# A change to a kernel

A Trainium2 kernel in raw Bass. Each change is traced through the code before it is run; then its result is given, and at the end why.

## The inputs

From the reference program:

~~~python
D_MODEL = 1024
BATCH = 1
SEQ = 256
DEPTH = 1
N_HEADS_ATTN = 8
HEAD_DIM = 64
D_ATTN = N_HEADS_ATTN * HEAD_DIM
Q_BLOCK = 128
D_SSM = D_MODEL // 2
SSM_GROUP = 16
N_SSM_GROUPS = D_SSM // SSM_GROUP
SSM_STATE = 64
DT_MIN = 1e-3
DT_MAX = 1e-1
N_EXPERT_GROUPS = 4
EXPERTS_PER_GROUP = 8
N_EXPERTS = N_EXPERT_GROUPS * EXPERTS_PER_GROUP
TOP_K = 2
D_EXPERT = D_MODEL // 4
D_IN_PROJ = 3 * D_ATTN + N_HEADS_ATTN + D_SSM + 2 * D_MODEL
EPS = 1e-6
NEG_INF = -1e30
DEPTH_2 = 2
N_MIXERS = 2
MEM_LEN = 256
MEM_HEADS = 4
MEM_WIDTH = MEM_HEADS * HEAD_DIM
MIX_WIDTH = D_MODEL - MEM_WIDTH
CONV_WIDTH = 31
MOBA_HEADS = MIX_WIDTH // HEAD_DIM
MOBA_BLOCK = 256
MOBA_TOPK = 3
Q_CHUNK = 64
N_GROUPS = 4
EXPERT_TOPK = 2
D_EXPERT_2 = 512
LN_EPS = 1e-5
DEEPNORM_ALPHA = (2 * DEPTH_2) ** 0.25
DEEPNORM_BETA = (8 * DEPTH_2) ** -0.25
N_CONV_LAYERS = (DEPTH_2 + 1) // 2
N_MOBA_LAYERS = DEPTH_2 // 2
_drawn_inputs = setup_inputs
def setup_inputs(seed=0):
    out = dict(first_inputs(seed))
    for name, value in second_inputs(seed + 1).items():
        if name != "x":
            out[name + "_2"] = value
    return out
def setup_inputs(seed=0):
    import zlib
    import numpy as np
    out = dict(_drawn_inputs(seed))
    spreads = {}
    factors = {'norm_mix_g': 3.116,
     'q_norm_g': 8.0,
     'k_norm_g': 5.363,
     'ssm_A_re': 64.0,
     'ssm_B_re': 3.074,
     'ssm_C_re': 2.871,
     'b_router_group': 12.714,
     'b_router_expert': 14.719,
     'conv_dw_b_2': 5.36,
     'conv_ln_g_2': 74.06,
     'conv_ln_b_2': 71.112,
     'b_rg_2': 7.703,
     'b_re_2': 21.683,
     'norm_ffn_g': 3.304}
    for name, (base, spread) in spreads.items():
        noise = np.random.default_rng([zlib.crc32(name.encode()), seed]).standard_normal(out[name].shape)
        drawn = base * np.exp(spread * noise) if base else spread * noise
        out[name] = __import__('jax').numpy.asarray(drawn.astype(out[name].dtype))
    for name, factor in factors.items():
        out[name] = (out[name] * factor).astype(out[name].dtype)
    return out
~~~

## The kernel

This version passes the check below. Parts that the changes do not touch are left out, as marked.

~~~python
from contextlib import ExitStack
import numpy as np
import concourse.bass as bass
from concourse import mybir
ALU = mybir.AluOpType
ACT = mybir.ActivationFunctionType
AX = mybir.AxisListType
F32 = mybir.dt.float32
I32 = mybir.dt.int32
P = 128
D = 1024
KD = D // P
T = 256
TH = T // P
HD = 64
NE, NG, EPG = 32, 4, 8
NR = NG + NE
TOP_K = 2
GROUP = {"e1": 4, "e2": 2, "e3": 2}
CAPS = {e: P // x for e, x in GROUP.items()}
STEPS = {e: NE // x for e, x in GROUP.items()}
# ... lines 22 to 28 stand in the diff
LEVELS = 7
TAPS = 31
MIX = 768
MT = MIX // P
# ... lines 33 to 35 left out
SLOT = 4096
NSLOT = 6
# ... lines 38 to 52 left out
NVEC = _n
# ... lines 54 to 58 left out
FIRST_LOADS = {"e1": (0, 1, 2, 3, 4, 5, 6, 7, 8, 9, 10, 11), "e2": (3, 4, 5, 0, 2, 1), "e3": (1, 2, 3, 4, 0, 5)}
def build(nc, ins, out):
    ctx = ExitStack()
    with ctx:
        _build(ctx, nc, ins, out)
def _build(ctx, nc, ins, out):
    def sb(name, shape, dt=F32):
        return ctx.enter_context(nc.sbuf_tensor(name, shape, dt))
    sems = {}
    def flag(name):
        if name not in sems:
# ... lines 70 to 75 stand in the diff
    ones_row = sb("ones", [P, 2 * P])
    ones = ones_row[:, 0:P]
    before = sb("before", [P, P])
    upto = sb("upto", [P, TH, T])
    mask = sb("mask", [P, TH, T])
    col_id = sb("col_id", [P, NIDS])
    vec = sb("vec", [P, NVEC])
    rows = sb("rows", [P, 2, D])
    head_sel = rows[:, 0, :].rearrange("p (h t) -> p h t", h=8)
    nF = sb("nF", [P, T])
    mem_k = sb("mem_k", [P, 2, T])
    mem_v = sb("mem_v", [P, TH, 256])
    wr = sb("wr", [P, KD, NR])
# ... lines 89 to 94 stand in the diff
        a = arena[:, off:off + n]
        if len(dims) == 1:
            return a
        names = "abcd"[:len(dims)]
        return a.rearrange(f"p ({' '.join(names)}) -> p {' '.join(names)}",
                           **{c: d for c, d in zip(names[:-1], dims[:-1])})
    V = lambda name: vec[:, VEC[name][0]:VEC[name][1]]
    gates = at(0, 16, T)
    h_tok = at(0, TH, D)
    qk_tok = at(2048, TH, 1024)
    zs = at(4096, 2, 4, HALF_T)
    tmp = at(5120, 2, 4, HALF_T)
    mixedT = at(4096, KD, T)
    ws = at(6144, 2, 2, 4, HALF_T)
    y_ssm = at(6144, NQ, T)
    v_tok = at(8192, TH, 512)
    qz1 = at(9216, 8, T)
    kT1 = at(11264, 4, T)
    uT = at(12288, NQ, T)
# ... lines 114 to 121 stand in the diff
    hpad = at(2048, MT, PAD + T)
    conv = at(3840, MT, T)
    sq = at(5376, MT, T)
    stat = at(6912, 4, T)
    qz2 = at(8192, 4, T)
    yT = at(9216, KD, T)
# ... lines 128 to 132 left out
    xh = at(0, TH, D)
    S = at(2048, 2, TH, P)
    Sw = at(2560, 2, TH, P)
    SwT = at(3072, T)
    xg = at(3328, 2, KD, P)
    sg = at(5376, 512)
    hT = at(5888, 4, P)
    og = at(6400, D)
    hh = at(7424, 512)
# ... lines 142 to 147 stand in the diff
    memT = at(13312, KD, T)
    wf = sb("wf", [P, KD, 8])
    lf = sb("lf", [P, 2, TH, 8])
    e_tab = sb("e_tab", [P, LEVELS + 1, 2, NJ])
    ssm_s = sb("ssm_s", [P, 16, NJ])
# ... lines 153 to 170 left out
    square_junk = at(14336, D)
    def rt_at(off, *dims):
        return at(8144 + off, *dims)
    r_L, r_gd, r_ge = rt_at(0, TH, NR), rt_at(72, TH, NG), rt_at(80, TH, NG)
    r_geq, r_gc, r_goh, r_pen = (rt_at(88 + 8 * n, TH, NG) for n in range(4))
    r_gmax, r_gfirst, r_gs, r_gw, r_m1, r_m2, r_f1, r_f2, r_d21, r_p2, r_rd, r_w1, r_w2 = (
        rt_at(120 + 2 * n, TH) for n in range(13))
# ... lines 178 to 189 stand in the diff
    plan, uses = {}, [0] * 8
    def use(name, bank):
        plan[name] = (bank, uses[bank])
        uses[bank] += 1
# ... lines 194 to 203 left out
    def plan_turn(name, first=2):
# ... lines 205 to 272 left out
    def open_bank(pe, *name):
        b, m = plan[name]
        if m:
            pe.wait_ge(bank_free[b], m)
        return b
    def close_bank(ins, *name):
        ins.then_inc(bank_full[plan[name][0]], 1)
# ... lines 280 to 283 left out
    def read_out(ins, *name):
        ins.then_inc(bank_free[plan[name][0]], 1)
    def evacuated(eng, *name):
        b, m = plan[name]
        eng.wait_ge(bank_free[b], m + 1)
# ... lines 289 to 297 left out
    used = [flag(f"used{s}") for s in range(2 * NSLOT)]
# ... lines 299 to 301 left out
    for part, (names, width) in enumerate(zip(STREAM, (3, NSLOT, NSLOT))):
# ... lines 303 to 314 left out
    def load_chunk(sp, c):
# ... lines 316 to 318 left out
        else:
            for half in range(2):
                if prior[half]:
                    sp.wait_ge(used[2 * s + half], prior[half] + SEED)
        sp.dma_start(ring[:, s, :], ins["stream"][CHUNKS.index(c)]).then_inc(loaded[2 * s], 16)
    def chunk(pe, c, inner):
        s, before_, _ = where[c]
        pe.wait_ge(loaded[2 * s], 16 * (before_ + 1))
        return ring[:, s, :].rearrange("p (k n) -> p k n", n=inner)
    def moe_slots(e, u):
        if e == "e1":
            return [(hs, 2, u) for hs in (6, 7, 8, 9, 10, 11, 0, 1, 4, 5, 2, 3)]
        return [(2 * w, 2, u) for w in range(6)]
# ... lines 332 to 338 stand in the diff
        + ["x2_0", "x2"] + [f"glu_in{n}" for n in range(MT)] + ["conv_done", "conv_off0", "conv_off2", "conv_off4", "conv_var", "ln21_var"]
        + moe_steps("e2") + ["ln22_var", "x3_0", "x3", "ln31_var"] + moe_steps("e3") + ["ln32_var", "x_final0", "x_final"],
        "act": ["x_sq", "x_rms", "ssm_dt", "ssm_mag", "ssm_sin", "qk_rms", "f_ln", "x1_sq", "x1_rms", "e1_ge", "e1_p2"]
# ... lines 342 to 350 left out
    def after(eng, who, name):
        eng.wait_ge(finished[who], milestones[who].index(name) + 1)
# ... lines 353 to 364 left out
    OVF_VEC = {e: 2 * x + 7 for e, x in GROUP.items()}
# ... lines 366 to 369 left out
    def _(sp):
        sp.dma_start(x_sb[:, :, :], ins["x"].rearrange("(h p) d -> p h d", p=P)).then_inc(flag("x_loaded"), 16)
        sp.dma_start(vec[:, :], ins["vec"]).then_inc(small_sem, 16)
# ... lines 373 to 380 stand in the diff
        for part, e in enumerate(("e1", "e2", "e3")):
            if part == 0:
                full(sp, "y", NQ - 1)
            base = moe_used[e]
            X = GROUP[e]
            last = STEPS[e] // 2 - 1
            def load_group(u, step, i):
                for w, (hs, per, at_u) in enumerate(moe_slots(e, u)):
                    sp.wait_ge(used[hs], i * per + (base[hs] + at_u + SEED))
                    load_expert(w, hs, step)
            def load_expert(w, hs, step):
                expert = step * X + w % X
                sp.dma_start(moe_view(e, hs), ins[e + ("_gate", "_up", "_down")[w // X]][expert, :, :]).then_inc(loaded[hs], 16)
# ... lines 394 to 404 left out
            with sp.If(n > 0):
                with sp.Fori(0, n) as k:
                    for w, (hs, per, _) in enumerate(moe_slots(e, 0)):
                        expert = sp.value_load(ovf[0:1, bass.ds(k * X + (NOVF + w % X), 1)], min_val=0, max_val=NE - 1)
                        sp.wait_ge(used[hs], moe_used[e][hs] + STEPS[e] // 2 * per + SEED)
                        sp.wait_ge(flag(e + "_ovf_pe"), k * OVF_PE + (2, 2, 4)[w // X])
                        sp.dma_start(moe_view(e, hs), ins[e + ("_gate", "_up", "_down")[w // X]][expert, :, :]).then_inc(
                            flag(e + f"_ovf_loaded{w // X}"), 16)
                sp.wait_ge(flag("moe_sum_ready"), int(e[1]))
# ... lines 414 to 416 left out
        for th, name in enumerate(("x_final0", "x_final")):
            after(sp, "vec", name)
            sp.dma_start(out[th * P:(th + 1) * P, :], x_sb[:, th, :]).then_inc(flag("stored"), 16)
        sp.wait_ge(flag("stored"), 32)
    @block.gpsimd
    def _(po):
        made = flag("pool_made")
        n = [0]
        def step(ins_):
            n[0] += 1
            ins_.then_inc(made, 1)
            po.wait_ge(made, n[0])
        step(po.memset(ident[:, :], 0.0))
        step(po.affine_select(out=ident[:, :], in_=ident[:, :], compare_op=ALU.not_equal, fill=1.0, base=0,
                              pattern=[[-1, P]], channel_multiplier=1))
        finish(po, "pool", "ident")
        step(po.memset(ones_row[:, :], 1.0))
        step(po.memset(before[:, :], 1.0))
        step(po.affine_select(out=before[:, :], in_=before[:, :], compare_op=ALU.is_gt, fill=0.0, base=0,
                              pattern=[[1, P]], channel_multiplier=-1))
        step(po.memset(upto[:, :, :], 1.0))
        step(po.memset(mask[:, :, :], 0.0))
        for h in range(TH):
            step(po.affine_select(out=upto[:, h, :], in_=upto[:, h, :], compare_op=ALU.is_ge, fill=0.0,
                                  base=-P * h, pattern=[[1, T]], channel_multiplier=-1))
            step(po.affine_select(out=mask[:, h, :], in_=mask[:, h, :], compare_op=ALU.is_ge, fill=MASKED,
# ... lines 443 to 454 stand in the diff
        pw = powers
        step(po.memset(pw[:, 0, :, 0:1], 1.0))
        step(po.memset(pw[:, 1, :, 0:1], 0.0))
        scratch = at(6144, 2, NJ * HALF_T // 2)
        for k in range(LEVELS):
            Lk = 1 << k
            er = e_pow(k, 0).unsqueeze(2).broadcast_to([P, NJ, Lk])
            ei = e_pow(k, 1).unsqueeze(2).broadcast_to([P, NJ, Lk])
            t1 = scratch[:, 0, 0:NJ * Lk].rearrange("p (j t) -> p j t", j=NJ)
            t2 = scratch[:, 1, 0:NJ * Lk].rearrange("p (j t) -> p j t", j=NJ)
            pr, pi = pw[:, 0, :, 0:Lk], pw[:, 1, :, 0:Lk]
            step(po.tensor_tensor(t1, pr, er, ALU.mult))
            step(po.tensor_tensor(t2, pi, ei, ALU.mult))
# ... lines 468 to 473 left out
    def _(pe):
        mm = pe.matmul
# ... lines 476 to 500 left out
        def to_tok(w, c0, c1, name, th, lhs, k0=0, K=KD, start=True, stop=True, close=True):
# ... lines 502 to 561 left out
        def moe(e, tok):
            F = 2 if e == "e1" else 4
            FW = F * P
            X, CAP, OV = GROUP[e], CAPS[e], OVF_VEC[e]
# ... lines 566 to 580 left out
            b = open_bank(pe, e + "rank")
            after(pe, "vec", e + "_sel")
            mm(psum[:, b, 0:NE], before[:, :], sel[:, 0, :], start=True, stop=True)
            mm(psum[:, b, NE:2 * NE], ones[:, :], sel[:, 0, :], start=True, stop=False)
            mm(psum[:, b, NE:2 * NE], before[:, :], sel[:, 1, :], start=False, stop=True)
            mm(psum[:, b, 2 * NE:3 * NE], ones[:, :], sel[:, 0, :], start=True, stop=False)
            last = mm(psum[:, b, 2 * NE:3 * NE], ones[:, :], sel[:, 1, :], start=False, stop=True)
            close_bank(last, e + "rank")
            for b in range(4, 8):
                pe.wait_ge(bank_free[b], before_moe[e][b])
            def gather(par, half):
                for k in range(4):
                    for th in range(TH):
# ... lines 594 to 599 stand in the diff
            with pe.Fori(0, STEPS[e] // 2) as i:
                for u in range(2):
                    def c(k, per=1):
# ... lines 603 to 608 stand in the diff
                    moe_wait(pe, e, "xgA", c(1))
                    moe_wait(pe, e, "xgB", c(1))
                    for g in range(2):
                        if g == 0:
                            moe_wait(pe, e, "hT", c(0))
                        else:
                            moe_wait(pe, e, "SwT", c(0))
                        for x in range(X):
# ... lines 617 to 627 stand in the diff
                    moe_wait(pe, e, "h", c(1))
                    for f in range(F):
                        last = pe.transpose(psum[:, 5, f * P:(f + 1) * P], hh[:, f * P:(f + 1) * P], ident[:, :])
                    last.then_inc(flag("moe_T"), 1)
                    moe_wait(pe, e, "outB", c(0))
                    gather(1 - u, 1)
                    for th in range(TH):
                        last = pe.transpose(psum[:, 6, th * P:(th + 1) * P], Sw[:, u, th, :], ident[:, :])
                    last.then_inc(flag("moe_Sw"), 1)
                    moe_wait(pe, e, "hT", c(1))
                    for x in range(X):
                        arrived(2 * X + x)
                    wv = [views[2 * X + x].rearrange("p (k n) -> p k n", n=D) for x in range(X)]
# ... lines 641 to 651 stand in the diff
                    moe_wait(pe, e, "outA", c(1))
                    for half in range(2):
                        if half:
                            moe_wait(pe, e, "outB", c(1))
                        for th in range(TH):
                            last = mm(psum[:, 2 * th + half, :], SwT[:, th * P:(th + 1) * P], og[:, half * 512:(half + 1) * 512],
# ... lines 658 to 661 left out
            ovp, ovv = flag(e + "_ovf_pe"), flag(e + "_ovf_vec")
            after(pe, "vec", e + "_items")
            n = pe.value_load(ovf[0:1, 2 * NOVF:2 * NOVF + 1], min_val=0, max_val=ITEMS[e] // X)
            with pe.If(n > 0):
                with pe.Fori(0, n) as k_:
                    pe.wait_ge(ovv, k_ * OV + 2 * X)
# ... lines 668 to 675 left out
                    pe.wait_ge(ovv, k_ * OV + (2 * X + 3))
                    for g in range(2):
                        pe.wait_ge(flag(e + f"_ovf_loaded{g}"), k_ * (16 * X) + 16 * X)
                        wv = [moe_view(e, moe_slots(e, 0)[X * g + x][0]).rearrange("p (k n) -> p k n", k=KD) for x in range(X)]
# ... lines 680 to 684 left out
                    pe.wait_ge(ovv, k_ * OV + (2 * X + 4))
# ... lines 686 to 688 left out
                    pe.wait_ge(ovv, k_ * OV + (2 * X + 5))
                    pe.wait_ge(flag(e + "_ovf_loaded2"), k_ * (16 * X) + 16 * X)
                    wv = [moe_view(e, moe_slots(e, 0)[2 * X + x][0]).rearrange("p (k n) -> p k n", n=D) for x in range(X)]
# ... lines 692 to 697 left out
                    pe.wait_ge(ovv, k_ * OV + OV)
                    for half in range(2):
                        for th in range(TH):
                            last = mm(psum[:, 2 * th + half, :], SwT[:, th * P:(th + 1) * P], og[:, half * 512:(half + 1) * 512],
                                      start=False, stop=False, skip_group_check=True)
                    last.then_inc(ovp, 1)
                    pe.wait_ge(ovp, k_ * OVF_PE + 2 * OVF_PE)
# ... lines 705 to 707 left out
        after(pe, "vec", "h_tok")
        turn_to_T("hT", h_tok)
        wait_T("hT")
        w = chunk(pe, "u", 512)
# ... lines 712 to 733 stand in the diff
        def gate(n):
            w = chunk(pe, f"g{n // 2}", 512)
            to_T(w, (2 * (n % 2), 2 * (n % 2) + 1), ("gate", n), xT)
        def project(name):
# ... lines 738 to 744 stand in the diff
        project("q")
        project("k")
        ssm_in(1)
        ssm_out(0)
        pe.wait_ge(small_sem, 16 * NSMALL)
        b = open_bank(pe, "f")
        for th in range(TH):
            for k in range(KD):
                last = mm(psum[:, b, th * 8:(th + 1) * 8], xT[:, k, th * P:(th + 1) * P], wf[:, k, :],
                          start=(k == 0), stop=(k == KD - 1))
        close_bank(last, "f")
# ... lines 756 to 763 left out
        last = mm(psum[0:8, b, 128:128 + T], lf[:, 1, 1, :], upto[:, 1, :], start=False, stop=True)
# ... lines 765 to 773 left out
        for w_, c0 in (("qT", 0), ("kT", 512)):
# ... lines 775 to 796 left out
        pe.wait_ge(flag("gelu"), NQ)
# ... lines 798 to 934 left out
    def _(ac):
        act = ac.activation
        chain = flag("act_chain")
        n_chain = [0]
        def step(ins_):
            n_chain[0] += 1
            ins_.then_inc(chain, 1)
            ac.wait_ge(chain, n_chain[0])
        def copy_out(name, dst, src):
            read_out(act(dst, src, ACT.Copy), *name)
        def attention(name, heads, out_T):
            N = 2 * heads
            def width(n):
# ... lines 948 to 966 left out
        def moe(e):
            F = 2 if e == "e1" else 4
            FW = F * P
            X = GROUP[e]
            def gathered(par):
                act(xg[:, par, 0:4, :], psum[:, 4, :].rearrange("p (k c) -> p k c", k=4), ACT.Copy).then_inc(flag("moe_xgA"), 1)
# ... lines 973 to 979 left out
            if e != "e3":
                ac.dma_start(wr[:, :, :], ins["wr"][int(e[1])]).then_inc(flag("router_w"), 16)
            moe_wait(ac, e, "gathA", 1)
            gathered(0)
            with ac.Fori(0, STEPS[e] // 2) as i:
                for u in range(2):
# ... lines 986 to 988 left out
                    ac.wait_ge(used[hs], i * per + (moe_used[e][hs] + at_u + 1 + SEED))
                    act(sg[:, 0:FW], psum[:, 5, 0:FW], ACT.Silu).then_inc(flag("moe_silu"), 1)
# ... lines 991 to 993 left out
                    act(hT[:, 0:F, :], psum[:, 5, 0:FW].rearrange("p (f c) -> p f c", f=F), ACT.Copy).then_inc(flag("moe_hT"), 1)
# ... lines 995 to 998 left out
            with ac.If(n > 0):
                with ac.Fori(0, n) as k_:
                    ac.wait_ge(flag(e + "_ovf_pe"), k_ * OVF_PE + (OVF_PE + 2))
                    act(sg[:, 0:FW], psum[:, 5, 0:FW], ACT.Silu).then_inc(flag(e + "_ovf_silu"), 1)
# ... lines 1003 to 1031 left out
        step(act(f_e, f_abs, ACT.Exp, scale=-1.0))
        step(act(f_l, f_e, ACT.Ln, bias=1.0))
# ... lines 1034 to 1050 left out
        ac.dma_start(gain, ins["rows"][0:1, :].partition_broadcast(P)).then_inc(flag("gain_loaded"), 16)
# ... lines 1052 to 1054 left out
        ac.dma_start(mem_tok, ins["mem"].rearrange("(h p) d -> p h d", p=P)).then_inc(flag("mem_loaded"), 16)
# ... lines 1056 to 1063 left out
        def load_rows(a):
            for r in range(2):
                ac.dma_start(rows[:, r, :], ins["rows"][a + r:a + r + 1, :].partition_broadcast(P)).then_inc(flag(f"rows{a}"), 16)
# ... lines 1067 to 1126 left out
    def _(ve):
        chain = flag("vec_chain")
        n_chain = [0]
        tt, ts, stt = ve.tensor_tensor, ve.tensor_scalar, ve.scalar_tensor_tensor
        def step(ins_):
            n_chain[0] += 1
            ins_.then_inc(chain, 1)
            ve.wait_ge(chain, n_chain[0])
        def counted(ins_):
            n_chain[0] += 1
            ins_.then_inc(chain, 1)
            return n_chain[0]
        def tell(name):
            finish(ve, "vec", name)
        def over(a, *shape):
            while len(a.shape) < len(shape):
                a = a.unsqueeze(len(a.shape))
            return a.broadcast_to(list(shape))
        def rows_over(a, n):
            return a.unsqueeze(1).broadcast_to([P, n, a.shape[1]])
# ... lines 1147 to 1167 left out
        def attention(name, heads, op, scalar, causal):
# ... lines 1169 to 1173 left out
            for n in range(N + 2):
# ... lines 1175 to 1189 left out
                if n < N:
                    evacuated(ve, name, "score", n)
                    ve.tensor_reduce(nmax[:, buf(n):buf(n) + 1], dst, AX.X, ALU.max, negate=True).then_inc(flag("attn_logits"), 1)
                if m >= 0:
                    Wm = unit(m)[2]
                    ve.wait_ge(chain, inverted)
                    ts(P_buf[:, buf(m), 0:Wm], P_buf[:, buf(m), 0:Wm], precip[:, buf(m):buf(m) + 1], None, ALU.mult).then_inc(flag("attn_probs"), 1)
# ... lines 1197 to 1218 left out
        def layer_norm(name, a, results):
            for th in range(TH):
                n = counted(ve.bn_aggr(bn2[:, th, :], bn6[:, th, :, :]))
            ve.wait_ge(chain, n)
# ... lines 1223 to 1227 left out
            for th in range(TH):
                xh_ = x_sb[:, th, :]
                step(stt(out=xh_, in0=xh_, scalar=bn2[:, th, 0:1], in1=rows[:, 0, :], op0=ALU.subtract, op1=ALU.mult))
                step(stt(out=xh_, in0=xh_, scalar=ln_r[:, th:th + 1], in1=rows[:, 1, :], op0=ALU.mult, op1=ALU.add))
                tell(results[th])
        def rms_norm(name, dst, by=None, results=None):
            after(ve, "act", name + "_sq")
            step(ts(rms_r, rms_ms, 1.0 / D, 1e-6, ALU.mult, ALU.add))
            tell(name + "_ms")
            after(ve, "act", name + "_rms")
            step(ve.reciprocal(rms_r, rms_r))
            for th in range(TH):
                r_ = rms_r[:, th:th + 1]
                if by is None:
                    step(ts(dst[:, th, :], x_sb[:, th, :], r_, None, ALU.mult))
# ... lines 1243 to 1248 stand in the diff
            X, CAP, OV, EXTRA = GROUP[e], CAPS[e], OVF_VEC[e], PASSES[e]
            last = STEPS[e] // 2 - 1
            n_e = int(e[1]) - 1
            step(ve.memset(og[:, 0:512], 0.0))
            tell(e + "_zero")
            take_T(e + "xT")
            src = full(ve, e + "logits")[:, 0:TH * NR].rearrange("p (h n) -> p h n", h=TH)
            read_out(tt(r_L, src, rows_over(brow[:, 8 + n_e * NR:8 + (n_e + 1) * NR], TH), ALU.add), e + "logits")
            evacuated(ve, e + "logits")
            step(ve.tensor_reduce(r_gmax, r_L[:, :, 0:NG], AX.X, ALU.max))
            step(tt(r_gd, r_L[:, :, 0:NG], over(r_gmax, P, TH, NG), ALU.subtract))
            tell(e + "_gd")
            def first_max(x, top, eq, cand, first, onehot, n):
# ... lines 1262 to 1279 left out
            step(ve.tensor_reduce(r_gs, r_ge, AX.X, ALU.add))
            step(ve.reciprocal(r_gw, r_gs))
            after(ve, "act", e + "_p2")
            step(ts(r_rd, r_p2, 1.0, None, ALU.add))
# ... lines 1284 to 1286 left out
            step(ve.memset(wcomb, 0.0))
            step(ve.memset(rank, -1.0))
            step(tt(r_t, r_oh1, over(r_w1, P, TH, NE), ALU.mult))
            step(tt(r_cand, r_oh2, over(r_w2, P, TH, NE), ALU.mult))
            step(tt(wcomb[:, :, 0:NE], r_t, r_cand, ALU.add))
            src = full(ve, e + "rank")
# ... lines 1293 to 1299 stand in the diff
                tt(s4, ids, over(rank[:, :, bass.ds(j * X, X)], P, TH, X, CAP), ALU.is_equal).then_inc(flag("moe_S"), 1)
                moe_wait(ve, e, "S", j * 2 + 1)
                tt(sw4, s4, over(wcomb[:, :, bass.ds(j * X, X)], P, TH, X, CAP), ALU.mult).then_inc(flag("moe_S"), 1)
            def gathered(par):
                ve.tensor_copy(xg[:, par, 4:8, :], psum[:, 7, :].rearrange("p (k c) -> p k c", k=4)).then_inc(flag("moe_xgB"), 1)
# ... lines 1305 to 1307 left out
            def step_(u, n, i):
                one_hot(1 - u, n + 1)
                hs, per, at_u = moe_slots(e, u)[2 * X - 1]
                ve.wait_ge(used[hs], i * per + (moe_used[e][hs] + at_u + 1 + SEED))
                moe_wait(ve, e, "silu", n + 1)
                tt(hh[:, 0:FW], sg[:, 0:FW], psum[:, 6, 0:FW], ALU.mult).then_inc(flag("moe_h"), 1)
                moe_wait(ve, e, "gathB", n + 2)
                gathered(1 - u)
                moe_wait(ve, e, "Sw", n + 1)
                ve.tensor_copy(SwT[:, :], psum[:, 6, 0:T]).then_inc(flag("moe_SwT"), 1)
                hs, per, at_u = moe_slots(e, u)[3 * X - 1]
# ... lines 1319 to 1354 stand in the diff
                step_(1, i * 2 + 1, i)
                step_(0, i * 2 + 2, i + 1)
            step_(1, STEPS[e] - 1, last)
            ovp, ovv = flag(e + "_ovf_pe"), flag(e + "_ovf_vec")
            n = ve.value_load(ovf[0:1, 2 * NOVF:2 * NOVF + 1], min_val=0, max_val=ITEMS[e] // X)
            with ve.If(n > 0):
                moe_wait(ve, e, "scattered", STEPS[e])
# ... lines 1362 to 1371 stand in the diff
                    for half, b in enumerate((4, 7)):
                        ve.tensor_copy(xg[:, 0, 4 * half:4 * half + 4, :], psum[:, b, :].rearrange("p (k c) -> p k c", k=4)).then_inc(ovv, 1)
                    ve.tensor_copy(SwT[:, :], psum[:, 6, 0:T]).then_inc(ovv, 1)
                    ve.wait_ge(flag(e + "_ovf_silu"), k_ + 1)
                    tt(hh[:, 0:FW], sg[:, 0:FW], psum[:, 6, 0:FW], ALU.mult).then_inc(ovv, 1)
                    ve.wait_ge(ovp, k_ * OVF_PE + (OVF_PE + 3))
                    ve.tensor_copy(hT[:, 0:F, :], psum[:, 5, 0:FW].rearrange("p (f c) -> p f c", f=F)).then_inc(ovv, 1)
                    ve.wait_ge(ovp, k_ * OVF_PE + (OVF_PE + 4))
                    for half, b in enumerate((4, 7)):
                        ve.tensor_copy(og[:, half * 512:(half + 1) * 512], psum[:, b, :]).then_inc(ovv, 1)
        rms_norm("x", h_tok)
        tell("h_tok")
# ... lines 1384 to 1390 left out
        step(stt(out=sc(7), in0=sc(6), scalar=-TWO_PI_HI, in1=s_th, op0=ALU.mult, op1=ALU.add))
        step(stt(out=sc(7), in0=sc(6), scalar=-TWO_PI_LO, in1=sc(7), op0=ALU.mult, op1=ALU.add))
        step(ts(sc(5), sc(7), SIN_MAX, -SIN_MAX, ALU.min, ALU.max))
        step(stt(out=sc(6), in0=sc(5), scalar=-1.0, in1=sc(5), op0=ALU.mult, op1=ALU.min))
# ... lines 1395 to 1398 left out
        for k in range(LEVELS):
# ... lines 1400 to 1402 left out
            ve.wait_ge(chain, n)
# ... lines 1404 to 1419 left out
        step(tt(sc(10), sc(10), sc(11), ALU.subtract))
        step(tt(sc(10), sc(10), sc(8), ALU.mult))
        after(ve, "pool", "zeros")
        cr, ci = (V(n).rearrange("p (j c) -> p j c", j=NJ) for n in ("c_re", "c_im"))
        fr_, fi_ = over(sc(9), P, NJ, 16), over(sc(10), P, NJ, 16)
        t1, t2 = (at(4096 + 256 * n, NJ, 16) for n in range(2))
        for c_ in range(2):
            step(tt(t1, cr, (fr_, fi_)[c_], ALU.mult))
            step(tt(t2, ci, (fi_, fr_)[c_], ALU.mult))
# ... lines 1429 to 1441 stand in the diff
            js = slice(4 * q, 4 * q + 4)
            c_t, s_t = powers[:, 0, js, :], powers[:, 1, js, :]
# ... lines 1444 to 1450 stand in the diff
                counted(tt(tmp, c_both, b_in, ALU.mult))
                n0 = counted(tt(zs[:, 0, :, :], s_t, b_in[:, 1, :, :], ALU.mult))
                n1 = counted(tt(zs[:, 1, :, :], s_t, b_in[:, 0, :, :], ALU.mult))
                if q:
                    ve.wait_ge(flag("ssm_y"), 2 * (q - 1) + half + 1)
                ve.wait_ge(chain, n0)
                counted(tt(w_[:, 0, :, :], tmp[:, 0, :, :], zs[:, 0, :, :], ALU.add))
                ve.wait_ge(chain, n1)
                step(tt(w_[:, 1, :, :], tmp[:, 1, :, :], zs[:, 1, :, :], ALU.subtract))
                if half:
                    for b in range(2, 6):
                        ve.sem_inc(bank_free[b], 1)
                for c_ in range(2):
# ... lines 1464 to 1467 left out
                ve.wait_ge(chain, n)
                counted(tt(tmp, c_both, zs, ALU.mult))
                n0 = counted(tt(w_[:, 0, :, :], s_t, zs[:, 1, :, :], ALU.mult))
                n1 = counted(tt(w_[:, 1, :, :], s_t, zs[:, 0, :, :], ALU.mult))
                ve.wait_ge(chain, n0)
                counted(tt(w_[:, 0, :, :], tmp[:, 0, :, :], w_[:, 0, :, :], ALU.subtract))
                ve.wait_ge(chain, n1)
# ... lines 1475 to 1509 left out
        step(stt(out=f_abs, in0=f_raw, scalar=-1.0, in1=f_raw, op0=ALU.mult, op1=ALU.max))
# ... lines 1511 to 1520 left out
        step(stt(out=lf_pos, in0=f_raw, scalar=0.0, in1=f_l, op0=ALU.min, op1=ALU.subtract))
# ... lines 1522 to 1528 left out
        read_out(ve.tensor_copy(nF[0:8, :], src[0:8, 128:128 + T]), "F")
# ... lines 1530 to 1574 left out
        def depthwise(n0):
            taps_before = n0 * TAPS
            for n in (n0, n0 + 1):
                ts(conv[:, n, :], hpad[:, n, 0:T], dw[:, n * TAPS:n * TAPS + 1], V("dw_b")[:, n:n + 1], ALU.mult, ALU.add).then_inc(tap, 1)
            with ve.Fori(0, PAD // TAP_STEP) as i:
                for d in range(TAP_STEP):
                    for n in (n0, n0 + 1):
                        ve.wait_ge(tap, i * (2 * TAP_STEP) + (taps_before + 2 * d + n - n0 + 1))
# ... lines 1583 to 1631 left out
def _tiles(w, c0, c1, slot=True):
# ... lines 1633 to 1646 left out
def _layout(a):
# ... lines 1648 to 1677 left out
    blk = np.zeros((2, P, NJ, P), np.float32)
# ... lines 1679 to 1712 left out
~~~

## The check

Each version is built for the chip and then run in the instruction-level simulator with its race detector on. The run must end, and the outputs must be finite and agree with the reference within bounds. A version can fail by a data race, a semaphore race, a deadlock, NaN or inf, wrong values, a read of memory that it has not written, or a refusal by the build. The simulator fills memory that was never written with NaN and refuses most reads of bytes that still belong to an earlier tile. The race detector takes semaphore waits and drains, with what follows from them, as order. Queue order serves between TensorE's matmuls and transposes, except in the row-tile case below; on another engine it does not order a compute instruction's write after an earlier compute instruction's read, whatever the distance. It also counts as data races, when nothing orders them, two engines on one PSUM bank and 32-partition quadrant, reads included; two matmuls from different row tiles of one tiling mode into one bank and quadrant; and two Pool instructions in which different Q7 cores both read or both write the same 16 partitions, the cores being counted from each operand's start partition. A wait on an engine's compute instruction covers its earlier compute instructions. Most reads of SBUF or PSUM bytes last written under another tensor's name are refused, padding included.

## Change 1, to the kernel above

~~~diff
--- before.py
+++ after.py
@@ -22,7 +22,8 @@
 PASSES = {e: T // c - 1 for e, c in CAPS.items()}
 ITEMS = {e: TOP_K * T // c for e, c in CAPS.items()}
 NOVF = max(ITEMS.values())
-NIDS = max(PASSES.values()) * NE
+NIDS = T + CAPS["e2"]
+BLOCK = 32
 NJ = 16
 NQ = 4
 HALF_T = 128
@@ -70,6 +71,7 @@
             sems[name] = ctx.enter_context(nc.semaphore(name))
         return sems[name]
     ring = sb("ring", [P, NSLOT, SLOT])
+    ring_flat = ring[:, :, :].rearrange("p s n -> p (s n)")
     x_sb = sb("x_sb", [P, TH, D])
     xT = sb("xT", [P, KD, T])
     ident = sb("ident", [P, P])
@@ -89,6 +91,8 @@
     brow = sb("brow", [P, 8 + 3 * NR])
     small = sb("small", [P, 256])
     ovf = sb("ovf", [P, 2 * NOVF + 2], I32)
+    split = sb("split", [P, NE // 2], I32)
+    slot_id = sb("slot_id", [P, P])
     arena = sb("arena", [P, 15360])
     def at(off, *dims):
         n = int(np.prod(dims))
@@ -114,8 +118,8 @@
     yg = at(13312, NQ, T)
     ya = at(14336, 4, T)
     powers = ring[:, 3, :].rearrange("p (c j t) -> p c j t", c=2, j=NJ)
-    b_blk = ring[:, 4:6, 0:2048].rearrange("p c (j s) -> p c j s", j=NJ)
-    c_blk = ring[:, 4:6, 2048:4096].rearrange("p c (j s) -> p c j s", j=NJ)
+    b_rows = ring[:, 4, 0:1024].rearrange("p (c q s) -> p c q s", c=2, q=NQ)
+    c_cols = ring[:, 4, 1024:2048].rearrange("p (c j n) -> p c j n", c=2, j=NJ)
     P_buf = rows[:, :, :].rearrange("p a (b t) -> p (a b) t", b=4)
     PT_buf = sb("PT_buf", [P, 2, T])
     gatez = at(0, MT, T)
@@ -142,6 +146,9 @@
     rank = at(7936, TH, NE + 4)
     wcomb = at(8008, TH, NE + 4)
     sel = at(8080, TH, NE)
+    slot = at(10048, TH, NE + 4)
+    hits = at(10880, TH, 2, P)
+    shares = at(11392, TH, 2, P)
     junk = at(12288, D)
     gain = rows[:, 0, :]
     mem_tok = at(9216, TH, D)
@@ -178,12 +185,10 @@
     r_EL, r_eq, r_cand, r_oh1, r_oh2, r_t = (rt_at(160 + 64 * n, TH, NE) for n in range(6))
     r_cnt, r_total = rt_at(600, NE), rt_at(632, 1)
     r_list, r_there = rt_at(640, 2 * NOVF + 2), rt_at(680, NOVF)
-    r_over, r_pos, r_expert = (rt_at(700 + NIDS * n, NIDS) for n in range(3))
-    rank3 = at(9560, TH, NIDS + 1)
-    wcomb3 = at(10012, TH, NIDS + 1)
-    HALF_ITEMS = 8
-    item_eq = at(10464, HALF_ITEMS * NIDS)
-    item_t = at(12256, HALF_ITEMS * NIDS)
+    r_extra, r_pos, r_caps = (rt_at(700 + NE * n, NE) for n in range(3))
+    r_past, r_prod = (rt_at(800 + NOVF * NE * n, NOVF, NE) for n in range(2))
+    r_over = at(10656, NE, max(PASSES.values()))
+    r_big, r_choice = (rt_at(1824 + NE // 2 * n, NE // 2) for n in range(2))
     psum = ctx.enter_context(nc.psum_tensor("psum", [P, 8, 512], F32))
     bank_full = [flag(f"bank_full{b}") for b in range(8)]
     bank_free = [flag(f"bank_free{b}") for b in range(8)]
@@ -332,7 +337,7 @@
     def moe_view(e, hs):
         return ring[:, hs // 2, (hs % 2) * 2048:(hs % 2) * 2048 + (2 if e == "e1" else 4) * 1024]
     def moe_steps(e):
-        return [e + n for n in ("_tok0", "_tok", "_zero", "_gd", "_sel", "_d21", "_items")]
+        return [e + n for n in ("_tok0", "_tok", "_zero", "_gd", "_sel", "_d21", "_split", "_items")]
     milestones = {
         "vec": ["x_ms", "h_tok", "ssm_adt", "ssm_angle", "ssm_powers2", "ssm_state0", "ssm_state1", "qk_ms", "f_abs",
                 "qk_tok", "logf"] + [f"ssm_state{n}" for n in range(2, 2 * NQ)] + ["y_ssm", "x1", "x1_ms"] + moe_steps("e1")
@@ -373,8 +378,11 @@
         sp.dma_start(wf[:, :, :], ins["wf"]).then_inc(small_sem, 16)
         sp.dma_start(brow[:, :], ins["brow"].partition_broadcast(P)).then_inc(small_sem, 16)
         load_chunk(sp, STREAM[0][0])
-        for c_ in range(2):
-            sp.dma_start(b_blk[:, c_, :, :], ins["b_blk"][c_]).then_inc(flag("b_loaded"), 16)
+        for jj in range(4):
+            r = slice(32 * jj, 32 * jj + 32)
+            for c_ in range(2):
+                own = ins["b_blk"][c_].rearrange("p (q j) s -> p q j s", q=NQ)[r, :, jj, :]
+                sp.dma_start(b_rows[r, c_, :, :], own).then_inc(flag("b_loaded"), 16)
         sp.dma_start(wr[:, :, :], ins["wr"][0]).then_inc(flag("router_w"), 16)
         for c in STREAM[0][1:]:
             load_chunk(sp, c)
@@ -443,12 +451,15 @@
                                   base=P * h, pattern=[[-1, T]], channel_multiplier=1))
         step(po.iota(col_id[:, :], pattern=[[1, NIDS]], base=0, channel_multiplier=0,
                      allow_small_or_imprecise_dtypes=True))
+        for c0, first, width in ((0, 2 * BLOCK, BLOCK), (BLOCK, 3 * BLOCK, BLOCK), (2 * BLOCK, 0, 2 * BLOCK)):
+            step(po.iota(slot_id[:, c0:c0 + width], pattern=[[1, width]], base=first, channel_multiplier=0,
+                         allow_small_or_imprecise_dtypes=True))
         step(po.memset(rows[:, 0, :], 1.0))
         step(po.affine_select(out=head_sel, in_=head_sel, compare_op=ALU.is_equal, fill=0.0, base=0,
                               pattern=[[-1, 8], [0, P]], channel_multiplier=1))
         step(po.memset(nF[:, :], 0.0))
         finish(po, "pool", "masks")
-        step(po.memset(c_blk, 0.0))
+        step(po.memset(ring[:, 4, 1024:2048], 0.0))
         step(po.memset(qz1, 0.0))
         finish(po, "pool", "zeros")
         after(po, "vec", "ssm_powers2")
@@ -594,6 +605,7 @@
                         last = mm(psum[:, (4, 7)[half], k * P:(k + 1) * P], tok[:, th, (4 * half + k) * P:(4 * half + k + 1) * P],
                                   S[:, par, th, :], start=(th == 0), stop=(th == TH - 1))
                 last.then_inc(flag(("moe_gathA", "moe_gathB")[half]), 1)
+            after(pe, "vec", e + "_split")
             moe_wait(pe, e, "S", 1)
             gather(0, 0)
             gather(0, 1)
@@ -603,6 +615,8 @@
                         return i * (2 * per) + (u * per + k)
                     slots = moe_slots(e, u)
                     views = [moe_view(e, s[0]) for s in slots]
+                    if e != "e1":
+                        chosen = pe.value_load(split[0:1, bass.ds(i * 2 + u, 1)], min_val=0, max_val=SLOT)
                     def arrived(w):
                         hs, per, at_u = slots[w]
                         pe.wait_ge(loaded[hs], i * (16 * per) + 16 * (lbase[hs] + at_u + 1))
@@ -617,11 +631,17 @@
                             arrived(X * g + x)
                         wv = [views[X * g + x].rearrange("p (k n) -> p k n", k=KD) for x in range(X)]
                         for k in range(KD):
-                            for x in range(X):
-                                last = mm(psum[x * CAP:(x + 1) * CAP, 5 + g, 0:FW], xg[:, u, k, x * CAP:(x + 1) * CAP], wv[x][:, k, :],
-                                          start=(k == 0), stop=(k == KD - 1))
-                                if k == KD - 1:
-                                    last.then_inc(used[slots[X * g + x][0]], 1)
+                            for n in range(4):
+                                r = slice(n * BLOCK, (n + 1) * BLOCK)
+                                if e == "e1":
+                                    w = wv[n][:, k, :]
+                                elif n:
+                                    w = wv[n == 1][:, k, :]
+                                else:
+                                    w = ring_flat[:, bass.ds(chosen + (2 * g * SLOT + k * FW), FW)]
+                                last = mm(psum[r, 5 + g, 0:FW], xg[:, u, k, r], w, start=(k == 0), stop=(k == KD - 1))
+                                if k == KD - 1 and (e == "e1" or n in (1, 3)):
+                                    last.then_inc(used[slots[X * g + (n if e == "e1" else n == 1)][0]], 1)
                     moe_wait(pe, e, "S", c(4, 2))
                     moe_wait(pe, e, "outA", c(0))
                     gather(1 - u, 0)
@@ -641,11 +661,17 @@
                     for half in range(2):
                         moe_wait(pe, e, ("xgA", "xgB")[half], c(2))
                         for f in range(F):
-                            for x in range(X):
-                                last = mm(psum[x * CAP:(x + 1) * CAP, (4, 7)[half], :], hT[:, f, x * CAP:(x + 1) * CAP],
-                                          wv[x][:, f, half * 512:(half + 1) * 512], start=(f == 0), stop=(f == F - 1))
-                                if half and f == F - 1:
-                                    last.then_inc(used[slots[2 * X + x][0]], 1)
+                            for n in range(4):
+                                r = slice(n * BLOCK, (n + 1) * BLOCK)
+                                if e == "e1":
+                                    w = wv[n][:, f, half * 512:(half + 1) * 512]
+                                elif n:
+                                    w = wv[n == 1][:, f, half * 512:(half + 1) * 512]
+                                else:
+                                    w = ring_flat[:, bass.ds(chosen + (4 * SLOT + f * D + half * 512), 512)]
+                                last = mm(psum[r, (4, 7)[half], :], hT[:, f, r], w, start=(f == 0), stop=(f == F - 1))
+                                if half and f == F - 1 and (e == "e1" or n in (1, 3)):
+                                    last.then_inc(used[slots[2 * X + (n if e == "e1" else n == 1)][0]], 1)
                         if half == 0:
                             last.then_inc(flag("moe_down"), 1)
                     moe_wait(pe, e, "SwT", c(1))
@@ -712,22 +738,22 @@
         to_T(w, (0, 1), ("u", 0), xT)
         to_T(w, (2, 3), ("u", 1), xT)
         def ssm_in(q):
+            for jj in range(4):
+                open_bank(pe, "bu", q, 2 + jj)
             for c_ in range(2):
-                for hb in range(2):
-                    bank = 2 + 2 * c_ + hb
-                    open_bank(pe, "bu", q, bank)
-                    for jj in (2 * hb, 2 * hb + 1):
-                        last = mm(psum[:, bank, (jj % 2) * T:(jj % 2 + 1) * T], b_blk[:, c_, 4 * q + jj, :], uT[:, q, :],
-                                  start=True, stop=True)
-                    close_bank(last, "bu", q, bank)
+                for jj in range(4):
+                    r = slice(32 * jj, 32 * jj + 32)
+                    last = mm(psum[:, 2 + jj, c_ * T:(c_ + 1) * T], b_rows[r, c_, q, :], uT[r, q, :], start=True, stop=True)
+                    if c_:
+                        close_bank(last, "bu", q, 2 + jj)
         def ssm_out(q):
             b = open_bank(pe, "y", q)
             for half in range(2):
                 after(pe, "vec", f"ssm_state{2 * q + half}")
-                for jj in range(4):
-                    for c_ in range(2):
-                        last = mm(psum[:, b, half * HALF_T:(half + 1) * HALF_T], c_blk[:, c_, 4 * q + jj, :], ws[:, half, c_, jj, :],
-                                  start=(jj == 0 and c_ == 0), stop=(jj == 3 and c_ == 1))
+                for c_ in range(2):
+                    for jj in range(4):
+                        last = mm(psum[32 * jj:32 * jj + 32, b, half * HALF_T:(half + 1) * HALF_T], c_cols[:, c_, 4 * q + jj, :],
+                                  ws[:, half, c_, jj, :], start=(c_ == 0), stop=(c_ == 1))
                 last.then_inc(flag("ssm_y"), 1)
             pe.wait_ge(flag("ssm_y"), 2 * q + 2)
             pe.sem_inc(bank_full[b], 1)
@@ -738,7 +764,7 @@
             w = chunk(pe, name, 512)
             for th in range(TH):
                 to_tok(w, 0, 512, (name, th), th, xT)
-        pe.wait_ge(flag("b_loaded"), 32)
+        pe.wait_ge(flag("b_loaded"), 8 * 16)
         evacuated(pe, "u", 0)
         ssm_in(0)
         evacuated(pe, "u", 1)
@@ -1243,6 +1269,21 @@
                 else:
                     step(stt(out=dst[:, th, :], in0=x_sb[:, th, :], scalar=r_, in1=by, op0=ALU.mult, op1=ALU.mult))
                     tell(results[th])
+        def split_pairs():
+            cnt, caps = (a.rearrange("p (j x) -> p x j", x=2) for a in (r_cnt, r_caps))
+            own, past, to = (a[:, :, 0:NE].rearrange("p h (j x) -> p h x j", x=2) for a in (rank, r_t, slot))
+            half = float(2 * BLOCK)
+            counted(ts(to[:, :, 1, :], own[:, :, 1, :], -1.0, float(P - 1), ALU.mult, ALU.add))
+            step(ts(r_big, cnt[:, 0, :], half, None, ALU.is_gt))
+            step(stt(out=r_big, in0=cnt[:, 1, :], scalar=float(BLOCK), in1=r_big, op0=ALU.is_le, op1=ALU.mult))
+            counted(ts(r_choice, r_big, -float(SLOT), float(SLOT), ALU.mult, ALU.add))
+            for x in range(2):
+                n = counted(ts(caps[:, x, :], r_big, float(BLOCK) * (1, -1)[x], half, ALU.mult, ALU.add))
+            ve.wait_ge(chain, n)
+            step(tt(r_t, rank[:, :, 0:NE], rows_over(r_caps, TH), ALU.is_ge))
+            for x in range(2):
+                n = counted(stt(out=to[:, :, x, :], in0=past[:, :, x, :], scalar=float(T), in1=(own, to)[x][:, :, x, :], op0=ALU.mult, op1=ALU.add))
+            step(ve.tensor_copy(split[:, :], r_choice))
         def moe(e):
             F = 2 if e == "e1" else 4
             FW = F * P
@@ -1293,7 +1334,26 @@
             step(stt(out=r_t, in0=src[:, 0:2 * NE].rearrange("p (h n) -> p h n", h=TH), scalar=1.0, in1=sel, op0=ALU.add, op1=ALU.mult))
             step(ts(rank[:, :, 0:NE], r_t, -1.0, None, ALU.add))
             read_out(ve.tensor_copy(r_cnt, src[:, 2 * NE:3 * NE]), e + "rank")
+            evacuated(ve, e + "rank")
+            if e == "e1":
+                step(ve.memset(r_caps, float(CAP)))
+            else:
+                split_pairs()
+            tell(e + "_split")
+            def one_hot_pair(par, j):
+                made = flag(e + "_hits")
+                ids = slot_id[:, :].unsqueeze(1).unsqueeze(1).broadcast_to([P, TH, 2, P])
+                pair = bass.ds(j * 2, 2)
+                tt(hits, ids, over(slot[:, :, pair], P, TH, 2, P), ALU.is_equal).then_inc(made, 1)
+                ve.wait_ge(made, j * 2 + 1)
+                tt(S[:, par, :, :], hits[:, :, 0, :], hits[:, :, 1, :], ALU.add).then_inc(flag("moe_S"), 1)
+                tt(shares, hits, over(wcomb[:, :, pair], P, TH, 2, P), ALU.mult).then_inc(made, 1)
+                ve.wait_ge(made, j * 2 + 2)
+                tt(Sw[:, par, :, :], shares[:, :, 0, :], shares[:, :, 1, :], ALU.add).then_inc(flag("moe_S"), 1)
             def one_hot(par, j):
+                if e != "e1":
+                    one_hot_pair(par, j)
+                    return
                 s4 = S[:, par, :, :].rearrange("p h (x c) -> p h x c", x=X)
                 sw4 = Sw[:, par, :, :].rearrange("p h (x c) -> p h x c", x=X)
                 ids = col_id[:, 0:CAP].unsqueeze(1).unsqueeze(1).broadcast_to([P, TH, X, CAP])
@@ -1319,36 +1379,33 @@
                 ve.wait_ge(used[hs], i * per + (moe_used[e][hs] + at_u + 1 + SEED))
                 ve.tensor_copy(og[:, 512:1024], psum[:, 7, :]).then_inc(flag("moe_outB"), 1)
             step_(0, 0, 0)
-            evacuated(ve, e + "rank")
-            step(ve.memset(rank3, -1.0))
-            step(ve.memset(wcomb3, 0.0))
-            over_, pos, expert = (r[:, 0:EXTRA * NE] for r in (r_over, r_pos, r_expert))
-            no_item = NIDS
-            for p in range(EXTRA):
-                own = slice(p * NE, (p + 1) * NE)
-                step(ts(over_[:, own], r_cnt, float((p + 1) * CAP), None, ALU.is_gt))
-                step(ve.tensor_copy(expert[:, own], col_id[:, 0:NE]))
-                step(ts(rank3[:, :, own], rank[:, :, 0:NE], -float((p + 1) * CAP), None, ALU.add))
-                step(ve.tensor_copy(wcomb3[:, :, own], wcomb[:, :, 0:NE]))
-            step(ve.tensor_tensor_scan(pos, ones_row[:, 0:EXTRA * NE], over_, 0.0, ALU.mult, ALU.add))
-            step(ve.tensor_copy(r_total, pos[:, EXTRA * NE - 1:EXTRA * NE]))
-            step(tt(pos, pos, over_, ALU.mult))
-            for n0 in range(0, ITEMS[e], HALF_ITEMS):
-                eq, prod = (r[:, 0:HALF_ITEMS * EXTRA * NE].rearrange("p (a b) -> p a b", a=HALF_ITEMS) for r in (item_eq, item_t))
-                step(tt(eq, rows_over(pos, HALF_ITEMS), over(col_id[:, 1 + n0:1 + n0 + HALF_ITEMS], P, HALF_ITEMS, EXTRA * NE), ALU.is_equal))
-                step(tt(prod, eq, rows_over(col_id[:, 0:EXTRA * NE], HALF_ITEMS), ALU.mult))
-                step(ve.tensor_reduce(r_list[:, n0:n0 + HALF_ITEMS], prod, AX.X, ALU.add))
-                step(tt(prod, eq, rows_over(expert, HALF_ITEMS), ALU.mult))
-                step(ve.tensor_reduce(r_list[:, NOVF + n0:NOVF + n0 + HALF_ITEMS], prod, AX.X, ALU.add))
-            there, items = r_there[:, 0:ITEMS[e]], r_list[:, 0:ITEMS[e]]
-            step(tt(there, r_total.broadcast_to([P, ITEMS[e]]), col_id[:, 0:ITEMS[e]], ALU.is_gt))
-            step(stt(out=items, in0=there, scalar=-float(no_item), in1=items, op0=ALU.mult, op1=ALU.add))
-            step(ts(items, items, float(no_item), None, ALU.add))
+            I = ITEMS[e]
+            over_ = r_over[:, :, 0:EXTRA]
+            past, prod = r_past[:, 0:I, :], r_prod[:, 0:I, :]
+            first_slot, expert, there = r_list[:, 0:I], r_list[:, NOVF:NOVF + I], r_there[:, 0:I]
+            passes = col_id[:, 0:EXTRA * CAP].rearrange("p (a c) -> p a c", c=CAP)[:, :, 0]
+            step(tt(r_cnt, r_cnt, r_caps, ALU.subtract))
+            step(tt(over_, over(r_cnt, P, NE, EXTRA), rows_over(passes, NE), ALU.is_gt))
+            step(ve.tensor_reduce(r_extra, over_, AX.X, ALU.add))
+            step(ve.tensor_tensor_scan(r_pos, ones_row[:, 0:NE], r_extra, 0.0, ALU.mult, ALU.add))
+            step(tt(past, rows_over(r_pos, I), over(col_id[:, 0:I], P, I, NE), ALU.is_le))
+            step(ve.tensor_reduce(expert, past, AX.X, ALU.add))
+            step(ts(r_extra, r_extra, float(CAP), None, ALU.mult))
+            step(tt(r_extra[:, 0:NE - 1], r_extra[:, 0:NE - 1], r_caps[:, 1:NE], ALU.subtract))
+            step(tt(r_extra[:, 0:NE - 1], r_extra[:, 0:NE - 1], r_caps[:, 0:NE - 1], ALU.add))
+            step(tt(prod, past, rows_over(r_extra, I), ALU.mult))
+            step(ve.tensor_reduce(first_slot, prod, AX.X, ALU.add))
+            step(stt(out=first_slot, in0=col_id[:, 0:I], scalar=float(CAP), in1=first_slot, op0=ALU.mult, op1=ALU.subtract))
+            step(ts(first_slot, first_slot, r_caps[:, 0:1], -float(T), ALU.add, ALU.add))
+            step(tt(there, r_pos[:, NE - 1:NE].broadcast_to([P, I]), col_id[:, 0:I], ALU.is_gt))
+            step(tt(first_slot, first_slot, there, ALU.mult))
+            step(ts(first_slot, first_slot, float(T), None, ALU.add))
+            step(tt(expert, expert, there, ALU.mult))
             first = there.rearrange("p (a b) -> p a b", b=X)[:, :, 0]
             step(ve.tensor_reduce(r_list[:, 2 * NOVF:2 * NOVF + 1], first, AX.X, ALU.add))
-            if ITEMS[e] < NOVF:
+            if I < NOVF:
                 for n0 in (0, NOVF):
-                    step(ve.memset(r_list[:, n0 + ITEMS[e]:n0 + NOVF], 0.0))
+                    step(ve.memset(r_list[:, n0 + I:n0 + NOVF], 0.0))
             step(ve.tensor_copy(ovf[:, 0:2 * NOVF + 1], r_list[:, 0:2 * NOVF + 1]))
             tell(e + "_items")
             with ve.Fori(0, last) as i:
@@ -1362,10 +1419,11 @@
                 with ve.Fori(0, n) as k_:
                     ve.wait_ge(ovp, k_ * OVF_PE + OVF_PE)
                     for x in range(X):
-                        item = ve.value_load(ovf[0:1, bass.ds(k_ * X + x, 1)], min_val=0, max_val=no_item)
+                        item = ve.value_load(ovf[0:1, bass.ds(k_ * X + x, 1)], min_val=0, max_val=T)
+                        expert = ve.value_load(ovf[0:1, bass.ds(k_ * X + (NOVF + x), 1)], min_val=0, max_val=NE - 1)
                         s3, sw3 = (a[:, 0, :, x * CAP:(x + 1) * CAP] for a in (S, Sw))
-                        rank_x, w_x = (a[:, :, bass.ds(item, 1)].broadcast_to([P, TH, CAP]) for a in (rank3, wcomb3))
-                        tt(s3, rows_over(col_id[:, 0:CAP], TH), rank_x, ALU.is_equal).then_inc(ovv, 1)
+                        rank_x, w_x = (a[:, :, bass.ds(expert, 1)].broadcast_to([P, TH, CAP]) for a in (rank, wcomb))
+                        tt(s3, rows_over(col_id[:, bass.ds(item, CAP)], TH), rank_x, ALU.is_equal).then_inc(ovv, 1)
                         ve.wait_ge(ovv, k_ * OV + (2 * x + 1))
                         tt(sw3, s3, w_x, ALU.mult).then_inc(ovv, 1)
                     ve.wait_ge(ovp, k_ * OVF_PE + (OVF_PE + 1))
@@ -1429,13 +1487,9 @@
             step(tt(t1, t1, t2, (ALU.subtract, ALU.add)[c_]))
             if c_:
                 step(ts(t1, t1, -1.0, None, ALU.mult))
-            t1q = t1.rearrange("p (q j) c -> p q j c", q=NQ)
-            blk = c_blk[:, c_, :, :].rearrange("p (q j) s -> p q j s", q=NQ)
-            for jj in range(4):
-                for o in range(2):
-                    r = slice(o * HD, (o + 1) * HD)
-                    col = (2 * jj + o) * 16
-                    n = counted(ve.tensor_copy(blk[r, :, jj, col:col + 16], t1q[r, :, jj, :]))
+            for o in range(2):
+                r = slice(o * HD, (o + 1) * HD)
+                n = counted(ve.tensor_copy(c_cols[r, c_, :, o * 16:(o + 1) * 16], t1[r, :, :]))
             ve.wait_ge(chain, n)
         carry = ssm_s[:, 12:16, 0:4]
         def ssm_states(q):
@@ -1444,7 +1498,7 @@
             c_both = c_t.unsqueeze(1).broadcast_to([P, 2, 4, HALF_T])
             for b in range(2, 6):
                 full(ve, "bu", q, b)
-            bu = psum[:, 2:6, :].rearrange("p (c b) (a t) -> p c (b a) t", c=2, a=2)
+            bu = psum[:, 2:6, :].rearrange("p j (c t) -> p c j t", c=2)
             for half in range(2):
                 b_in = bu[:, :, :, half * HALF_T:(half + 1) * HALF_T]
                 w_ = ws[:, half, :, :, :]
~~~

### Trace

1. Hunks in order.
- Constants: NIDS becomes T+CAPS["e2"]=256+64=320; BLOCK=32.
- `ring_flat` views the ring as [P, 24576].
- New tensors: `split` [P,16] I32 and `slot_id` [P,128].
- `b_blk`/`c_blk` become `b_rows`/`c_cols` inside ring slot 4.
- Arena: `slot`, `hits`, `shares`, the r_ list and `r_over` are placed; rank3, wcomb3 and the item buffers go.
- A `_split` milestone is added.
- b loads become 8 DMAs on `b_loaded`.
- Pool: three iotas, and a smaller memset.
- PE moe: wait on `_split`, `value_load`, and gate/up/down matmuls over four 32-row blocks, with `used` increments at n in (1,3).
- `ssm_in`/`ssm_out` use row tiles and column tiles.
- Vector: `split_pairs`, `one_hot_pair`, a new item list, overflow by expert and first slot, C copies, and the bu view.

2. Arena space. `r_extra`, `r_pos`, `r_caps` take offsets 700 to 796. `r_past` and `r_prod` take 512 each (16·32), 800 to 1824. `r_big` and `r_choice` end at 1856, which is 8144+1856=10000. `slot` is 10048..10120, `r_over` is 10656+32·7=10880, `hits` 10880..11392, `shares` ..11904. Nothing overlaps and 15360 is not reached.

3. b loads and `ssm_in`. Is the wait count right? Four jj times two c_ give 8 DMAs of 16, and the wait is `8 * 16`. Source [32,4,128] matches `b_rows[r, c_]`. Row tile jj writes only bank 2+jj, for c_=0 and c_=1, so no bank receives two row tiles within a call. Each bank closes on its c_=1 matmul, and `open_bank` guards reuse. The view "p j (c t) -> p c j t" gives bu [P,2,4,256], matching columns c_*T.

4. `ssm_out`. Four column tiles write partitions 32jj of one bank, start at c_=0, stop at c_=1. The Trainium skill's PSUM page makes the zero region bank × written quadrant, so start in quadrant jj does not clear another quadrant's bits. At half=1 a start clears the bits of half 0's columns, whose sums are complete; the data stay. The C copies put o*16 columns in the j block, [64,16,16] on both sides, and `ve.wait_ge(chain, n)` follows. The memset covers exactly ring[:,4,1024:2048], and vector waits for "zeros".

5. Slot arithmetic for e2 and e3. slot_id columns 0..31 hold 64..95, 32..63 hold 96..127, 64..127 hold 0..63.
- Big (cnt0>64, cnt1<=32): caps 96 and 32, choice 0. Expert 0's ranks 64..95 fall in block 0; expert 1's 127-rank is 96..127, in block 1.
- Not big: caps 64/64, choice 4096. Expert 1 takes 64..127, blocks 0 and 1.
- Unselected rank -1 gives -1 or 128, matching nothing. Past the cap +256 applies; the smallest for x=1 is 127-255+256=128. No false match.

Block 0 thus uses expert 0 when big, else expert 1, as `chosen` says.

6. Dynamic weights. For e2, w sits at hs=2w, ring slot w, flat offset w*4096. Gate/up reads `chosen + 2*g*4096 + k*512`; the largest end is 4096+8192+3584+512=16384. Down's largest end is 4096+16384+3072+512+512=24576, exactly the ring. Both experts' `arrived` waits precede the matmuls. `split` is written before `tell(e + "_split")`, and PE waits on that milestone before its `value_load`.

7. `one_hot_pair` counters. For j=0, hits raises `made` to 1 with a wait for 1, and shares raises it to 2 with a wait for 2. j=1 gives 3 and 4. The wait on shares covers the earlier S add, so rewriting hits is ordered. The wait on the next hits covers the Sw add before shares is rewritten. moe_S rises twice per j, as PE's `c(4, 2)` expects. At j=16 columns 32:34 of `slot` are never set here, but the arena's yT range 9216..11264 holds them under the same tensor; the result feeds only the gather past the last step. wcomb's pad is zeroed.

8. Overflow list. It now counts cnt-caps in CAP steps, and `r_pos <= item` counted over experts gives the expert index. The `first_slot` sum telescopes: for item in expert e it is CAP·item - CAP·extras before e + caps[e]. Check: sum of (extra·CAP - caps[i+1] + caps[i]) over i<e gives CAP·before + caps[0] - caps[e]; subtracted, then caps[0] added, leaves caps[e] plus CAP per pass. The -T, times there, +T parks absent items at 256, reading col_id 256..320, which NIDS=320 holds and no rank reaches.

9. The `used` increments, since the slots are signalled at new places. PE gate/up, e2, k=7:
`if k == KD - 1 and (e == "e1" or n in (1, 3)):`
`last.then_inc(used[slots[X * g + (n if e == "e1" else n == 1)][0]], 1)`
For g=1 and X=2: n=0 no increment; n=1 increments slots[3], which is hs=6; n=2 none; n=3 increments slots[2], which is hs=4. As permission to reload the ring this is sound: expert 1 is read only by n=0 and n=1, and expert 0's last read is n=3.

10. Does anything else use those semaphores? Yes, vector takes one as the sign that bank 6 is complete:
`hs, per, at_u = moe_slots(e, u)[2*X - 1]`
`ve.wait_ge(used[hs], i * per + (moe_used[e][hs] + at_u + 1 + SEED))`
`tt(hh[:, 0:FW], sg[:, 0:FW], psum[:, 6, 0:FW], ALU.mult)`
Index 2*X-1 is 3, hs=6. Before the change x=1 was the last matmul of the loop. Now hs=6 is raised by n=1, with the k=7 matmuls of n=2 (partitions 64..95) and n=3 (96..127) still to come into bank 5+g=6.

11. Is another wait between them? `moe_wait(ve, e, "silu", n + 1)` is raised by ScalarE after its bank 5 read, which concerns g=0; its own wait's choice of hs is in lines left out. Nothing shown makes silu follow g=1's n=3. PE's own `moe_wait(pe, e, "h", c(1))` runs the other way. So the bank 6 read of partitions 64..127 is unordered with two PE writes, at every step of e2 and e3.

12. The same shape recurs at `og[:, 512:1024]`: vector waits on `moe_slots(e, u)[3*X - 1]`, index 5, raised in down's half 1 by n=1, while n=2 and n=3 still write bank 7. e1 is spared, since there index n=3 is the last increment and equals 2X-1=7 or 3X-1=11.

13. Weighing. The layout, slot arithmetic, counts and bounds hold up. The one fault is that a ring-release semaphore doubles as the bank-complete sign and now fires two matmuls early. The Trainium skill's PSUM page says two engines on one bank × quadrant need a semaphore between them, and none covers n=2 and n=3. It does not depend on data, and e2 always runs. The forecast is a data race between PE writes and the vector read of bank 6, first met in e2 (ScalarE's bank 5 read may meet it sooner).

Verdict before the run: it fails with a data race (chance of passing: 4 in 100).

### Result

The version failed with a data race.

~~~text
PsumBankConflict: PSUM bank conflict (core 0): Activation READ(psum) and the earlier PE WRITE(psum) both use PSUM bank 5, partitions 64-95, and nothing orders them: the earlier instruction is PE instruction #1848 and engine Activation is only synchronized with PE instructions through #1847.
Prior Instruction I-3112 :  PE Matmult out=[dt.float32@psum_set+264704:[[4096, 32], [1, 512]]] in=[dt.float32@ring_set+3584:[[24576, 128], [1, 512]], dt.float32@arena_set+4288:[[15360, 128], [1, 32]]] start_tensor_calc=False stop_tensor_calc=True tile_size=(128, 32) tile_position=(0, 64) 
Current Instruction I-5579 : ACT Activation wait:S[used2]>=R[Activation_tmp_5576] out=[dt.float32@arena_set+5376:[[15360, 128], [1, 512]]] in=[dt.float32@psum_set+2560:[[4096, 128], [1, 512]], 0, 1, 0] func=ActivationFunctionType.Silu  update:S[moe_silu]++1
~~~

## Trying a fix

Steps 9 to 13 found it; the message shows bank 5's instance. `used2` is slot index 1; PE #1848, partitions 64-95, k=7 at ring offset 3584, is n=2, just after the increment at n=1. Expert 1's release must come last, in gate, up and down.

~~~diff
--- before.py
+++ after.py
@@ -632,5 +632,5 @@
                         wv = [views[X * g + x].rearrange("p (k n) -> p k n", k=KD) for x in range(X)]
                         for k in range(KD):
-                            for n in range(4):
+                            for n in ((0, 1, 2, 3) if e == "e1" else (2, 3, 0, 1)):
                                 r = slice(n * BLOCK, (n + 1) * BLOCK)
                                 if e == "e1":
@@ -641,6 +641,6 @@
                                     w = ring_flat[:, bass.ds(chosen + (2 * g * SLOT + k * FW), FW)]
                                 last = mm(psum[r, 5 + g, 0:FW], xg[:, u, k, r], w, start=(k == 0), stop=(k == KD - 1))
-                                if k == KD - 1 and (e == "e1" or n in (1, 3)):
-                                    last.then_inc(used[slots[X * g + (n if e == "e1" else n == 1)][0]], 1)
+                                if k == KD - 1 and (e == "e1" or n < 2):
+                                    last.then_inc(used[slots[X * g + n][0]], 1)
                     moe_wait(pe, e, "S", c(4, 2))
                     moe_wait(pe, e, "outA", c(0))
@@ -662,5 +662,5 @@
                         moe_wait(pe, e, ("xgA", "xgB")[half], c(2))
                         for f in range(F):
-                            for n in range(4):
+                            for n in ((0, 1, 2, 3) if e == "e1" else (2, 3, 0, 1)):
                                 r = slice(n * BLOCK, (n + 1) * BLOCK)
                                 if e == "e1":
@@ -671,6 +671,6 @@
                                     w = ring_flat[:, bass.ds(chosen + (4 * SLOT + f * D + half * 512), 512)]
                                 last = mm(psum[r, (4, 7)[half], :], hT[:, f, r], w, start=(f == 0), stop=(f == F - 1))
-                                if half and f == F - 1 and (e == "e1" or n in (1, 3)):
-                                    last.then_inc(used[slots[2 * X + (n if e == "e1" else n == 1)][0]], 1)
+                                if half and f == F - 1 and (e == "e1" or n < 2):
+                                    last.then_inc(used[slots[2 * X + n][0]], 1)
                         if half == 0:
                             last.then_inc(flag("moe_down"), 1)
~~~

In e2 and e3 the blocks run 2, 3, 0, 1, so the increment on slot X * g + 1 or 2 * X + 1 follows every write to its bank. Block 0 may read either expert; expert 0 is released with that block and expert 1 after it. Each slot still receives one increment per step, and `moe_down` still sits on the last matmul. The remaining risk is a later fault in e2 or the overflow that this stop hid. Chance of passing: 86 in 100.

The patched version passed the check.

The pass confirms the cure in e2 and e3 (the patched version was not run on a chip). The down-projection hunk was not tested alone. Expert 1's release moves from second to last of four blocks, expert 0's from last to third. "Expert 1's release must come last" is too strong: the readers' waits could have moved instead, though the lines that choose ScalarE's `hs` are left out.

## Why change 1 failed

The deciding rule comes from the Trainium skill's PSUM page and the check: two engines on one bank × quadrant need a semaphore between them, and here its increment must cover the last write. Before the change, in e2 and e3, x=1 was the last matmul of each loop, so the increment that released expert 1's slot also meant a complete bank. A chip could raise `PSUM_COLLISION`, or Silu could read unfinished sums (not run).

The trace in hindsight. The forecast was right, and steps 9 to 12 decided it. The trace led with vector's bank 6 read; the run stopped at the twin, ScalarE's bank 5 read, which step 13 allowed for. Step 11 left that wait open because the lines that choose its `hs` are left out, and `used2` closes it: hs=2 is index X-1=1. Step 2's "Nothing overlaps" holds only among the buffers it lists: `slot` and `r_over`, for example, share bytes with `yT`, and that their uses do not meet in time rests partly on left-out lines. Steps 10 and 12 named the further reads of banks 6 and 7. In the patched version both reads are ordered after the last matmul into their bank, since n=1 comes last there too. Its pass supports the slot arithmetic and bounds in the simulator.

To carry over. When a change splits or reorders matmuls around a buffer-release semaphore, list every wait on that semaphore. If another engine reads it as "bank complete", its wait must cover the last matmul into the bank and quadrants it reads, for example through an increment on that matmul or on a later one.
